# A change to a kernel

A Trainium2 kernel in Tile. Each change is traced through the code before it is run; then its result is given, and at the end why.

## The inputs

From the reference program:

~~~python
D_MODEL = 2048
BATCH = 1
SEQ = 512
DEPTH = 1
HEAD_DIM = 128
N_HEADS_SB = 8
N_HEADS_DSA = 8
N_IDX_HEADS = 16
IDX_DIM = 64
TOPK_MAX = 256
D_FF = 5632
CONV_WIDTH = 3
N_BUCKETS = 32
MAX_DISTANCE = 128
Q_BLOCK = 128
EPS = 1e-6
W_SB = N_HEADS_SB * HEAD_DIM
W_DSA = N_HEADS_DSA * HEAD_DIM
IN_SIZES = (W_SB, W_SB, W_SB, W_DSA, W_DSA, W_DSA,
            N_IDX_HEADS * IDX_DIM, IDX_DIM, N_IDX_HEADS, D_MODEL, D_MODEL)
P_IN = 3 * W_SB + 3 * W_DSA + N_IDX_HEADS * IDX_DIM + IDX_DIM + N_IDX_HEADS + 2 * D_MODEL
kernel_name = 'hybrid_stickbreak_dsa_convffn_block'
_drawn_inputs = setup_inputs
def setup_inputs(seed: int = 0) -> dict:
    key = jax.random.key(seed)
    ks = jax.random.split(key, 20)
    f32 = jnp.float32
    def nrm(k, shape, fan_in):
        return jax.random.normal(k, shape, f32) * fan_in ** -0.5
    return {
        'x': jax.random.normal(ks[0], (BATCH, SEQ, D_MODEL), f32),
        'c': jax.random.normal(ks[1], (BATCH, D_MODEL), f32),
        'w_ada': 0.5 * nrm(ks[2], (DEPTH, D_MODEL, 6 * D_MODEL), D_MODEL),
        'b_ada': 0.01 * jax.random.normal(ks[3], (DEPTH, 6 * D_MODEL), f32),
        'g_mix': 1.0 + 0.05 * jax.random.normal(ks[4], (DEPTH, D_MODEL), f32),
        'w_in': nrm(ks[5], (DEPTH, D_MODEL, P_IN), D_MODEL),
        'w_o_sb': nrm(ks[6], (DEPTH, W_SB, D_MODEL), W_SB),
        'w_o_dsa': nrm(ks[7], (DEPTH, W_DSA, D_MODEL), W_DSA),
        'w_out': nrm(ks[8], (DEPTH, D_MODEL, D_MODEL), D_MODEL),
        'rel_bias': 0.5 * jax.random.normal(ks[9], (N_BUCKETS, N_HEADS_DSA), f32),
        'g_ffn': 1.0 + 0.05 * jax.random.normal(ks[10], (DEPTH, D_MODEL), f32),
        'w_gate': nrm(ks[11], (DEPTH, D_MODEL, D_FF), D_MODEL),
        'w_up': nrm(ks[12], (DEPTH, D_MODEL, D_FF), D_MODEL),
        'conv_w': nrm(ks[13], (DEPTH, CONV_WIDTH, D_FF), CONV_WIDTH),
        'conv_b': 0.01 * jax.random.normal(ks[14], (DEPTH, D_FF), f32),
        'w_down': nrm(ks[15], (DEPTH, D_FF, D_MODEL), D_FF),
        'g_final': 1.0 + 0.05 * jax.random.normal(ks[16], (D_MODEL,), f32),
    }
def setup_inputs(seed=0):
    import zlib
    import numpy as np
    out = dict(_drawn_inputs(seed))
    spreads = {}
    factors = {'b_ada': 5.336, 'g_mix': 5.743, 'rel_bias': 4.001, 'g_ffn': 3.661, 'conv_b': 25.533}
    for name, (base, spread) in spreads.items():
        noise = np.random.default_rng([zlib.crc32(name.encode()), seed]).standard_normal(out[name].shape)
        drawn = base * np.exp(spread * noise) if base else spread * noise
        out[name] = __import__('jax').numpy.asarray(drawn.astype(out[name].dtype))
    for name, factor in factors.items():
        out[name] = (out[name] * factor).astype(out[name].dtype)
    return out
~~~

## The kernel

This version passes the check below. Parts that the changes do not touch are left out, as marked.

~~~python
import math
from contextlib import ExitStack
import numpy as np
import concourse.bass as bass
import concourse.tile as tile
from concourse import mybir
from concourse._compat import with_exitstack
from concourse.masks import make_identity
F32 = mybir.dt.float32
F32R = mybir.dt.float32r
AF = mybir.ActivationFunctionType
OP = mybir.AluOpType
S = 512
D = 2048
KT = D // 128
TT = S // 128
HD = 128
NH = 8
NIX = 16
DIX = 64
NSEL = 128
DFF = 5632
FT = DFF // 128
NB = 32
EPS = 1e-6
C_QSB, C_KSB, C_VSB = 0, 1024, 2048
C_QDS, C_KDS, C_VDS = 3072, 4096, 5120
C_QIX, C_KIX, C_GSB, C_GDS = 6144, 7168, 7248, 9296
SH1, SC1, GT1, SH2, SC2, GT2 = range(6)
FILL = -3.3e38
CAUSAL = -3.0e38
# ... lines 32 to 37 stand in the diff
    half = NB // 2
    nf = np.maximum(n, 1).astype(np.float32)
    big = half + (np.log(nf / np.float32(half)) / np.float32(math.log(128 / half)) * np.float32(NB - half)).astype(np.int32)
    b = np.where(n < half, n, np.minimum(big, NB - 1))
    return (np.arange(NB)[:, None] == b[None, :]).astype(np.float32)
@with_exitstack
def block_kernel(ctx, tc, x, c, w_ada, b_ada, g_mix, w_in, w_o_sb, w_o_dsa, w_out, rel_bias,
                 g_ffn, w_gate, w_up, conv_w, conv_b, w_down, g_final, buckets, out, dbg=None):
    nc = tc.nc
    x, w_ada, w_in, w_o_sb, w_o_dsa, w_out = x[0], w_ada[0], w_in[0], w_o_sb[0], w_o_dsa[0], w_out[0]
    w_gate, w_up, conv_w, w_down, out = w_gate[0], w_up[0], conv_w[0], w_down[0], out[0]
    def pool(name, bufs, space=None):
        kw = {} if space is None else {"space": space}
        return ctx.enter_context(tc.tile_pool(name=name, bufs=bufs, **kw))
    const = pool("const", 1)
    small = pool("small", 8)
    slots = pool("slots", NSLOT)
    wraw = pool("wraw", 3)
    araw = pool("araw", 2)
    wsp = pool("wsp", 3)
    psum = pool("psum", 8, bass.MemoryType.PSUM)
    dram = pool("dram", 1, bass.MemoryType.DRAM)
    ctx.enter_context(tc.manual_schedule())
    def T(dt=F32):
        return slots.tile([128, 512], dt, tag="slot", name="slot")
    def ps():
        return psum.tile([128, 512], F32, tag="ps", name="ps")
    def dump(name, ap):
# ... lines 66 to 75 stand in the diff
    def advance(q, n=1):
        while q and n > 0:
            try:
                next(q[0])
                n -= 1
            except StopIteration:
                q.pop(0)
    def drain(q):
        while q:
            advance(q)
    def load(spec):
        w, k0, nk, c0, nn, kind = spec
        raw = wraw.tile([128, 1024], F32, tag="raw", name="raw")
        r = raw[:, 0:nk * nn]
        (nc.scalar if kind is True else nc.sync).dma_start(r.rearrange("p (k n) -> p k n", n=nn),
                          w[128 * k0:128 * (k0 + nk), c0:c0 + nn].rearrange("(k p) n -> p k n", p=128))
        return r
    def convert(r, spec):
        h = wsp.tile([128, 1792], F32R, tag="wh", name="wh")
        l = wsp.tile([128, 1792], F32R, tag="wl", name="wl")
        nn = spec[4]
        if spec[5] != "seven":
            h, l = h[:, 0:r.shape[1]], l[:, 0:r.shape[1]]
            nc.scalar.copy(h, r)
            (nc.gpsimd if spec[5] else nc.vector).tensor_sub(l, r, h.bitcast(F32))
            yield h.rearrange("p (k n) -> p k n", n=nn), l.rearrange("p (k n) -> p k n", n=nn)
            return
        r = r.rearrange("p (q k n c) -> p q k n c", q=2, k=2, n=2)
        a11, a12, a21, a22 = r[:, :, 0, 0], r[:, :, 1, 0], r[:, :, 0, 1], r[:, :, 1, 1]
        sm = araw.tile([128, 1024], F32, tag="araw", name="sums").rearrange("p (q s c) -> p q s c", q=2, s=4)
        s1, s2, s3, s4 = (sm[:, :, i] for i in range(4))
        h = h.rearrange("p (q s c) -> p q s c", q=2, s=7)
        l = l.rearrange("p (q s c) -> p q s c", q=2, s=7)
        r2 = r.rearrange("p q k n c -> p q k (n c)")
        def parts(d, src):
            a = h[:, :, d].rearrange("p q s c -> p q (s c)")
            nc.scalar.copy(a, src)
            nc.vector.tensor_sub(l[:, :, d].rearrange("p q s c -> p q (s c)"), src, a.bitcast(F32))
        nc.gpsimd.tensor_sub(s3, a11, a21)
        nc.gpsimd.tensor_sub(s2, a22, s3)
        nc.gpsimd.tensor_sub(s4, a12, s2)
        nc.vector.tensor_add(s1, a21, a22)
        parts(slice(0, 1), r2[:, :, 0, 0:128])
# ... lines 119 to 144 stand in the diff
    rows = T()[:, 0:128]
    cv = const.tile([128, KT], F32, name="cv")
    nc.sync.dma_start(cv, c[0].rearrange("(p k) -> p k", k=KT))
# ... lines 148 to 168 stand in the diff
    nc.vector.memset(ones, 1.0)
    cst = T()
    nc.vector.memset(cst[:, 0:128], -1.0)
    nc.gpsimd.affine_select(out=cst[:, 128:256], in_=cst[:, 0:128], pattern=[[-1, 128]],
                            compare_op=OP.is_ge, fill=0.0, base=0, channel_multiplier=1)
    nc.vector.memset(cst[:, 384:512], 0.0)
    nc.gpsimd.affine_select(out=cst[:, 256:384], in_=cst[:, 384:512], pattern=[[1, 128]],
                            compare_op=OP.is_gt, fill=-2.0 ** 100, base=0, channel_multiplier=-1)
    ones_r = const.tile([128, 128], F32R, name="ones_r")
    nc.vector.tensor_copy(ones_r, cst[:, 0:128])
    tri_r = const.tile([128, 128], F32R, name="tri_r")
    nc.vector.tensor_copy(tri_r, cst[:, 128:256])
    past_r = const.tile([128, 128], F32R, name="past_r")
    nc.vector.tensor_copy(past_r, cst[:, 256:384])
    ident_r = const.tile([128, 128], F32R, name="ident_r")
    nc.vector.tensor_copy(ident_r, ident)
    mask = const.tile([128, 1280], F32, name="mask")
    moff = [0, 128, 384, 768]
    nc.gpsimd.memset(mask[:, 0:128], 0.0)
    nc.gpsimd.affine_select(out=mask[:, 0:128], in_=mask[:, 0:128], pattern=[[-1, 128]], compare_op=OP.is_ge,
                            fill=NEG, base=0, channel_multiplier=1)
    c_act = const.tile([128, KT], F32, name="c_act")
    nc.scalar.activation(c_act, cv, AF.Silu)
    vecs = const.tile([128, 128], F32, name="vecs")
    pv = ps()
    nc.tensor.transpose(pv[:, 0:128], rows, ident)
    nc.vector.tensor_copy(vecs, pv[:, 0:128])
    def mm3(o, sh, sl, mh, ml, start, stop, skip=False):
        nc.tensor.matmul(o, lhsT=sh, rhs=mh, start=start, stop=False, skip_group_check=skip)
        nc.tensor.matmul(o, lhsT=sh, rhs=ml, start=False, stop=False, skip_group_check=skip)
        nc.tensor.matmul(o, lhsT=sl, rhs=mh, start=False, stop=stop, skip_group_check=skip)
    def proj_t(w, c0, nt, acts, done, k0=0, k1=KT, width=128, early=False):
        st = {}
        def go(h, l, kk, nk):
            if kk == k0:
                st["b"] = [ps() for _ in range(nt)]
            for k in range(kk, kk + nk):
                ah, al = acts[k]
                for n in range(nt):
                    c = slice(n * width, (n + 1) * width)
                    mm3(st["b"][n][0:width, :], h[:, k - kk, c], l[:, k - kk, c], ah, al, k == k0, k == k1 - 1)
            if kk + nk == k1:
                done(st["b"])
        for kk in range(k0, k1, 4):
            nk = min(4, k1 - kk)
            U(w, kk, nk, c0, nt * width, lambda h, l, kk=kk, nk=nk: go(h, l, kk, nk), early)
    def proj_n(w, c0, acts, done):
        st = {}
        def go(h, l, kk):
            if kk == 0:
                st["b"] = [ps() for _ in range(2)]
            for k in range(kk, kk + 4):
                ah, al = acts[k]
                for t in range(TT):
                    s = slice(128 * t, 128 * (t + 1))
                    o = st["b"][t // 2][:, 256 * (t % 2):256 * (t % 2) + 256]
                    mm3(o, ah[:, s], al[:, s], h[:, k - kk, :], l[:, k - kk, :], k == 0 and t % 2 == 0, k == KT - 1 and t % 2 == 1, True)
            if kk + 4 == KT:
                done(st["b"])
        for kk in range(0, KT, 4):
            U(w, kk, 4, c0, 256, lambda h, l, kk=kk: go(h, l, kk))
    PRODUCTS = ((0, 0), (1, 1), (6, 2), (2, 6), (3, 3), (4, 4), (5, 5))
    def right_factors(f0, f1, put):
        t12, t34 = T(), T()
        a, b = slice(0, 256), slice(256, 512)
# ... lines 234 to 238 left out
        nc.scalar.copy(one[:, a], f0[:, a])
        nc.vector.tensor_sub(one[:, b], f0[:, a], one[:, a].bitcast(F32))
        res = [(one[:, a], one[:, b])]
        for t in (f1, t12, t34):
            h, l = T(F32R), T(F32R)
            nc.scalar.copy(h, t)
            nc.vector.tensor_sub(l, t, h.bitcast(F32))
            res += [(h[:, a], l[:, a]), (h[:, b], l[:, b])]
        put.append(res)
    def seven_products(banks, h, l, q, right, first, last):
        for i, (a, b) in enumerate(PRODUCTS):
            mh, ml = right[b]
            mm3(banks[i // 2][:, 256 * (i % 2):256 * (i % 2) + 256], h[:, q, a], l[:, q, a], mh, ml,
                first and i % 2 == 0, last and (i % 2 == 1 or i == 6), True)
    def combine(banks):
        P = [banks[i // 2][:, 256 * (i % 2):256 * (i % 2) + 256] for i in range(7)]
        c0, c1, w = T(), T(), T()
        a, b = slice(0, 256), slice(256, 512)
        nc.scalar.copy(w[:, a], P[0])
        nc.vector.tensor_add(w[:, b], P[5], w[:, a])
        nc.vector.tensor_add(c0[:, a], P[1], w[:, a])
# ... lines 260 to 262 left out
        nc.vector.tensor_add(c0[:, b], P[2], w[:, b])
        nc.vector.tensor_add(c1[:, b], P[4], c1[:, b])
        return c0, c1
    def proj_seven(ws, factors, before=None):
        st = [None] * len(ws)
        def go(h, l, i, k0):
            if k0 == 0:
                st[i] = [ps() for _ in range(4)]
            for q in range(2):
                m = k0 // 2 + q
                seven_products(st[i], h, l, q, factors[m], m == 0, m == KT // 2 - 1)
            if k0 + 4 == KT:
                ws[i][2](st[i])
        for k0 in range(0, KT, 4):
            if before is not None:
                F(lambda k0=k0: before(k0))
            for i, (w, c0, _) in enumerate(ws):
                US(w, k0, c0, lambda h, l, i=i, k0=k0: go(h, l, i, k0))
    def split(src, scale=1.0):
        h, l = T(F32R), T(F32R)
        nc.scalar.activation(h, src, AF.Copy, scale=scale)
        if scale == 1.0:
            nc.vector.tensor_sub(l, src, h.bitcast(F32))
        else:
            nc.vector.scalar_tensor_tensor(l, src, scale, h.bitcast(F32), op0=OP.mult, op1=OP.subtract)
        return h, l
    modv = const.tile([128, 96], F32, name="modv")
    def ada_step(acc, raw, k0, nk):
        for k in range(nk):
            s = c_act[:, k0 + k:k0 + k + 1]
            if k0 + k == 0:
                nc.vector.tensor_scalar(acc, raw[:, k, :], s, None, op0=OP.mult)
            else:
                nc.vector.scalar_tensor_tensor(acc, raw[:, k, :], s, acc, op0=OP.mult, op1=OP.add)
    def ada(vec, c0, cn):
        nk = 1024 // cn
        col = vec * D + c0
        acc = T()[:, 0:cn]
        pend = []
        def get(k0):
            raw = araw.tile([128, 1024], F32, tag="araw", name="araw").rearrange("p (k n) -> p k n", n=cn)
            nc.sync.dma_start(raw, wav[:, k0:k0 + nk, col:col + cn])
            pend.append((k0, raw))
        get(0)
        get(nk)
        while pend:
            k0, raw = pend.pop(0)
            ada_step(acc, raw, k0, nk)
            if k0 + 2 * nk < KT:
                get(k0 + 2 * nk)
            yield
        yield
        ada_end(vec, c0, cn, acc)
        yield
    fin = []
    def ada_end(vec, c0, cn, acc):
        p = ps()
        n = cn // 128
        for i in range(n):
            nc.tensor.matmul(p[:, i:i + 1], lhsT=acc[:, 128 * i:128 * (i + 1)], rhs=ones[:, 0:1], start=True, stop=True)
        j = vec * KT + c0 // 128
        nc.vector.tensor_add(modv[:, j:j + n], p[:, 0:n], vecs[:, j:j + n])
    smix = const.tile([128, KT], F32, name="smix")
    sffn = const.tile([128, KT], F32, name="sffn")
    def rstd_of(ssq, n):
        m = small.tile([128, n], F32, tag="rs", name="rs_m")
        nc.vector.tensor_scalar(m, ssq, 1.0 / D, EPS, op0=OP.mult, op1=OP.add)
        sq = small.tile([128, n], F32, tag="rs", name="rs_q")
        nc.scalar.activation(sq, m, AF.Sqrt)
        y = small.tile([128, n], F32, tag="rs", name="rs_y")
        nc.vector.reciprocal(y, sq)
        u = small.tile([128, n], F32, tag="rs", name="rs_u")
        nc.vector.tensor_mul(u, y, y)
        nc.vector.tensor_mul(u, u, m)
        nc.vector.tensor_scalar(u, u, -0.5, 1.5, op0=OP.mult, op1=OP.add)
        r = small.tile([128, n], F32, tag="rs", name="rs_r")
        nc.vector.tensor_mul(r, y, u)
        return r
    def spread(r):
        pb = ps()
        for t in range(TT):
            dg = T()[:, 0:128]
            nc.vector.tensor_scalar(dg, ident, r[:, t:t + 1], None, op0=OP.mult)
            nc.tensor.matmul(pb[:, 128 * t:128 * (t + 1)], lhsT=ones, rhs=dg, start=True, stop=True)
        rb = T()
        nc.vector.tensor_copy(rb, pb)
        return rb
    def modulate(tiles, rb, put):
        us = {}
        def first(i):
            src, s, _ = tiles[i]
            us[i] = T()
            nc.vector.scalar_tensor_tensor(us[i], src, s, rb, op0=OP.mult, op1=OP.mult)
        first(0)
        for i, (_, _, sh) in enumerate(tiles):
            u = us.pop(i)
            h, l = T(F32R), T(F32R)
            nc.scalar.activation(h, u, AF.Identity, bias=sh)
            if i + 1 < len(tiles):
                first(i + 1)
            if i % 2:
                nc.scalar.activation(u, u, AF.Identity, bias=sh)
                nc.gpsimd.tensor_sub(l, u, h.bitcast(F32))
# ... lines 366 to 459 stand in the diff
            nc.tensor.transpose(pw[:, 16 * t:16 * (t + 1)], wix[:, 128 * t:128 * (t + 1)], ident[0:16, 0:16])
        wq = const.tile([128, TT, NIX], F32, name="wq")
        nc.vector.tensor_copy(wq, pw[:, 0:64].rearrange("p (t h) -> p t h", h=NIX))
        for i in range(1, TT):
            n = 128 * (i + 1)
            score = T()
            for hh in range(NIX):
                r = slice(64 * (hh % 2), 64 * (hh % 2) + 64)
                qh, ql = qix[hh // 2]
                q = slice(128 * i, 128 * (i + 1))
                p = ps()
                mm3(p[:, 0:n], qh[r, q], ql[r, q], kih[r, 0:n], kil[r, 0:n], True, True)
                t = T()
                nc.scalar.activation(t[:, 0:n], p[:, 0:n], AF.Relu)
                if hh == 0:
                    nc.vector.tensor_scalar(score[:, 0:n], t[:, 0:n], wq[:, i, 0:1], None, op0=OP.mult)
                else:
                    nc.vector.scalar_tensor_tensor(score[:, 0:n], t[:, 0:n], wq[:, i, hh:hh + 1], score[:, 0:n],
                                                   op0=OP.mult, op1=OP.add)
                if hh % 4 == 3:
                    yield
            nc.gpsimd.affine_select(out=score[:, 128 * i:n], in_=score[:, 128 * i:n], pattern=[[-1, 128]],
                                    compare_op=OP.is_ge, fill=CAUSAL, base=0, channel_multiplier=1)
            back.insert(0, top_keys(i, score))
    def top_keys(i, score):
        n = 128 * (i + 1)
        for k in range(NSEL // 8):
            m8 = small.tile([128, 8], F32, tag="m8", name="m8")
            nc.vector.max(out=m8, in_=score[:, 0:n])
            nc.vector.match_replace(out=score[:, 0:n], in_to_replace=m8, in_values=score[:, 0:n], imm_value=FILL)
            if k % 2 == 1:
                yield
        nc.vector.tensor_scalar(mask[:, moff[i]:moff[i] + n], score[:, 0:n], FILL, NEG, op0=OP.not_equal, op1=OP.mult)
    skew = []
    def distances():
        rb_s = const.tile([NB, NH], F32, name="rb_s")
        nc.sync.dma_start(rb_s, rel_bias)
        rev_d = dram.tile([NH, TAB], F32, name="rev_d")
        for a in range(0, TAB, 320):
            bk = T()[0:NB, 0:320]
            nc.sync.dma_start(bk, buckets[:, a:a + 320])
            p = ps()
# ... lines 502 to 505 left out
            yield
        for hd in range(NH):
            sk = dram.tile([128, TAB + 1], F32, name=f"skew{hd}")
            src = rev_d[hd:hd + 1, :]
            nc.sync.dma_start(sk[:, 0:TAB], bass.AP(tensor=src.tensor, offset=src.offset, ap=[[0, 128], [1, TAB]]))
            skew.append(sk)
            yield
# ... lines 513 to 517 left out
    def split_three(u):
        h, l = three(F32R), three(F32R)
        for a, b, c, w in zip(h, l, u, WIDTH):
# ... lines 521 to 524 left out
    def pv_mm(v, ah, al):
        o = ps()
        for j in range(TT):
            for m, (s, w) in enumerate(((v[0], ah), (v[0], al), (v[1], ah))):
                nc.tensor.matmul(o[:, 128 * j:512], lhsT=s[j], rhs=seg(w, j), start=j == 0 and m == 0, stop=j == TT - 1 and m == 2)
        t = T()
        nc.scalar.copy(t, o)
        od = dram.tile([128, 512], F32, name=f"o{len(o_d)}")
        nc.scalar.dma_start(od, t)
        o_d.append(od)
    o_d = []
    def sb_head(q, k, v, hd):
        qh, ql = q
        kh, kl = k
        z = [None] * TT
        uf = three()
        for j in (2, 3, 1, 0):
            n = 512 - 128 * j
            z[j] = ps()
            kk, qq = slice(128 * j, 128 * j + 128), slice(128 * j, 512)
            mm3(z[j][:, 0:n], kh[:, kk], kl[:, kk], qh[:, qq], ql[:, qq], True, True)
            nc.scalar.activation(seg(uf, j), z[j][:, 0:n], AF.Abs)
        for i in (2, 1, 0):
            t = uf[i][:, 0:WIDTH[i]]
            nc.scalar.activation(t, t, AF.Exp, scale=-1.0)
            nc.scalar.activation(t, t, AF.Ln, bias=1.0)
        for j in (2, 3, 1, 0):
            t = seg(uf, j)
            nc.vector.scalar_tensor_tensor(t, z[j][:, 0:512 - 128 * j], 0.0, t, op0=OP.max, op1=OP.add)
            nc.gpsimd.affine_select(out=t[:, 0:128], in_=t[:, 0:128], pattern=[[1, 128]], compare_op=OP.is_gt,
                                    fill=0.0, base=0, channel_multiplier=-1)
        sp = split_three(uf)
        yield
        yield
        af = three()
        for j in reversed(range(TT)):
            n = 512 - 128 * j
            nc.tensor.matmul(z[j][:, 0:128], lhsT=ident_r, rhs=past_r, start=False, stop=False, skip_group_check=True)
            for m, w in enumerate(sp):
                nc.tensor.matmul(z[j][:, 0:n], lhsT=tri_r, rhs=seg(w, j), start=False, stop=j == TT - 1 and m == 1,
                                 skip_group_check=True)
            for jj in range(j + 1, TT):
                for m, w in enumerate(sp):
                    nc.tensor.matmul(z[j][:, 128 * (jj - j):n], lhsT=ones_r, rhs=seg(w, jj), start=False,
                                     stop=jj == TT - 1 and m == 1, skip_group_check=True)
            nc.scalar.activation(seg(af, j), z[j][:, 0:n], AF.Exp)
        ah, al = split_three(af)
        yield
        yield
        pv_mm(v, ah, al)
        yield
    def ds_head(q, k, v, hd):
        qh, ql = q
# ... lines 578 to 582 left out
        for i in range(TT):
# ... lines 584 to 586 left out
        yield
        for i in range(TT):
            n = 128 * (i + 1)
            bm = seg(bms, 3 - i)
            p = ps()
            qq = slice(128 * i, 128 * i + 128)
            mm3(p[:, 0:n], qh[:, qq], ql[:, qq], kh[:, 0:n], kl[:, 0:n], True, True)
            mx = small.tile([128, 1], F32, tag="sm", name="mx")
            nc.vector.tensor_tensor_reduce(out=bm, in0=p[:, 0:n], in1=bm, scale=1.0, scalar=CAUSAL,
                                           op0=OP.add, op1=OP.max, accum_out=mx)
            nx = small.tile([128, 1], F32, tag="sm", name="nx")
            nc.vector.tensor_scalar(nx, mx, -1.0, None, op0=OP.mult)
            sm = small.tile([128, 1], F32, tag="sm", name="sum")
            nc.scalar.activation(bm, bm, AF.Exp, bias=nx, accum_out=sm)
            rc = small.tile([128, 1], F32, tag="sm", name="rc")
            nc.vector.reciprocal(rc, sm)
            nc.vector.tensor_scalar(bm, bm, rc, None, op0=OP.mult)
        yield
        yield
        ah, al = three(F32R), three(F32R)
        for j in range(TT):
            p = ps()
            n = 512 - 128 * j
            for i in range(j, TT):
                nc.tensor.transpose(p[:, 128 * (i - j):128 * (i - j) + 128], seg(bms, 3 - i)[:, 128 * j:128 * j + 128], ident)
            nc.scalar.copy(seg(ah, j), p[:, 0:n])
            nc.vector.tensor_sub(seg(al, j), p[:, 0:n], seg(ah, j).bitcast(F32))
        yield
        yield
        pv_mm(v, ah, al)
        yield
    def heads(cols, head):
        for pr in range(NH // 2):
            cq, ck, cvv = (c + 256 * pr for c in cols)
            st = {}
            def q_done(banks, st=st):
                st["q"] = [split(p, HD ** -0.5) for p in banks]
            def k_done(banks, st=st):
                st["k"] = [split(p) for p in banks]
            def v_done(banks, st=st, pr=pr):
                v = [split(p) for p in banks]
                for e in range(2):
                    vs = tuple([v[j // 2][m][:, 256 * (j % 2) + 128 * e:256 * (j % 2) + 128 * e + 128] for j in range(TT)]
# ... lines 630 to 639 stand in the diff
    F(lambda: back.append(distances()))
    F(lambda: back.extend(ada(v, 512 * g, 512) for v in (GT1, SC2, SH2) for g in range(4)))
    F(lambda: rate.__setitem__(0, 2))
    heads((C_QSB, C_KSB, C_VSB), sb_head)
    heads((C_QDS, C_KDS, C_VDS), ds_head)
    sg_d = {}
    def gate_done(tiles, n):
        for u, p in enumerate(tiles):
            t = T()
            nc.scalar.activation(t, p, AF.Sigmoid)
            sg_d[n + u] = dram.tile([128, 512], F32, name=f"sg{n + u}")
            nc.scalar.dma_start(sg_d[n + u], t)
    def gate_col(n):
        return (C_GSB if n < KT else C_GDS) + 128 * (n % KT)
    PLAIN = 4
    rf = []
    def hidden_factors():
        for m in range(KT // 2):
            f = []
            for h, l in hT[2 * m:2 * m + 2]:
                f.append(T())
                (nc.vector if len(f) == 1 else nc.gpsimd).tensor_add(f[-1], h.bitcast(F32), l.bitcast(F32))
            right_factors(f[0], f[1], rf)
            yield
    F(lambda: front.append(hidden_factors()))
    for i in range(PLAIN):
        proj_t(w_in, gate_col(2 * i), 2, hT, lambda b, n=2 * i: gate_done(b, n))
    def plain_done():
        while len(rf) < 4:
            advance(front)
        drain(back)
    F(plain_done)
    def hidden_rest(k0):
        while len(rf) < min(KT // 2, k0 // 2 + 4):
            advance(front)
        if len(rf) == KT // 2:
            hT.clear()
    todo = [(w_in, gate_col(n), lambda b, n=n: gate_done(combine(b), n)) for n in range(2 * PLAIN, 2 * KT, 2)]
# ... lines 678 to 682 left out
    def outputs():
        rf.clear()
        for n, od in enumerate(o_d):
            t = T()
            nc.sync.dma_start(t, od)
            (o_sb if n < NH else o_ds).append(split(t))
    F(outputs)
    def p_done(banks, n, second):
        for u, p in enumerate(banks):
            t = T()
            nc.sync.dma_start(t, sg_d[n + u + (KT if second else 0)])
# ... lines 694 to 696 left out
            else:
                mg.append(t)
    F(lambda: rate.__setitem__(0, 1))
    F(lambda: back.extend([conv_vectors()] + [ada(GT2, 512 * g, 512) for g in range(4)]))
    for n in range(0, KT, 2):
        proj_t(w_o_sb, 128 * n, 2, o_sb, lambda b, n=n: p_done(b, n, False), k1=NH)
        proj_t(w_o_dsa, 128 * n, 2, o_ds, lambda b, n=n: p_done(b, n, True), k1=NH)
    def merged_parts():
        nc.vector.scalar_tensor_tensor(sffn, modv[:, SC2 * KT:SC2 * KT + KT], 1.0, vecs[:, 112:128], op0=OP.add, op1=OP.mult)
        for m in mg:
            mT.append(split(m))
        mg.clear()
    F(merged_parts)
    x1T = []
    sq2 = mask[:, 0:512]
    def out_done(banks, n0):
        for u, p in enumerate(banks):
            d = n0 + u
            xt = T()
            nc.sync.dma_start(xt, xT_d[d])
            y = T()
            nc.vector.scalar_tensor_tensor(y, p, modv[:, GT1 * KT + d:GT1 * KT + d + 1], xt, op0=OP.mult, op1=OP.add)
            if d == 0:
                nc.scalar.activation(sq2, y, AF.Square)
            else:
                sq = T()
                nc.scalar.activation(sq, y, AF.Square)
                (nc.vector if d > 12 else nc.gpsimd).tensor_add(sq2, sq2, sq)
            x1T.append(y)
    for n0 in range(0, KT, 2):
        proj_t(w_out, 128 * n0, 2, mT, lambda b, n0=n0: out_done(b, n0))
    h2 = []
    x1_d = {}
    cvec = const.tile([128, 176], F32, name="cvec")
    def second_norm():
        pb = ps()
        for t in range(TT):
            nc.tensor.matmul(pb[:, t:t + 1], lhsT=sq2[:, 128 * t:128 * (t + 1)], rhs=ones[:, 0:1], start=True, stop=True)
        ss2 = const.tile([128, TT], F32, name="ss2")
        nc.vector.tensor_copy(ss2, pb[:, 0:TT])
        r2 = rstd_of(ss2, TT)
        for n in range(4):
            for t in range(TT):
                x1_row(n, t)
        rb2 = spread(r2)
        h2_gen.append(factors_two(rb2))
    h2_gen = []
    def factors_two(rb2):
        us = {}
        def first(d):
# ... lines 747 to 784 left out
    F(lambda: drain(back))
# ... lines 786 to 797 left out
    def gate_up(f0):
# ... lines 799 to 802 left out
        def u_done(banks):
            drain(front)
# ... lines 805 to 816 left out
    acc = {}
# ... lines 818 to 843 left out
        acc[t, n] = T()
        nc.vector.tensor_mul(acc[t, n], p, gt2b[n])
    def y_rest(t, n):
        a = acc[t, n]
        (nc.vector if n > 1 else nc.gpsimd).tensor_add(a, a, x1n.pop((t, n)))
        junk = T()
        nc.scalar.activation(junk, a, AF.Square, accum_out=ssf[:, t, n:n + 1])
# ... lines 851 to 862 left out
    banks = {}
    held = []
# ... lines 865 to 902 left out
    for half in range(2):
        F(lambda half=half: x1_load(half))
# ... lines 905 to 909 left out
def kernel(**inputs):
# ... lines 911 to 915 left out
    args = [nc.dram_tensor(n, a.shape, mybir.dt.from_np(a.dtype), kind="ExternalInput").ap() for n, a in arrays.items()]
    args.append(nc.dram_tensor("out_0_dram", (1, S, D), F32, kind="ExternalOutput").ap())
# ... lines 918 to 921 left out
~~~

## The check

Each version is built for the chip and then run in the instruction-level simulator with its race detector on. The run must end, and the outputs must be finite and agree with the reference within bounds. A version can fail by a data race, a semaphore race, a deadlock, NaN or inf, wrong values, a read of memory that it has not written, or a refusal by the build. The simulator fills memory that was never written with NaN and refuses most reads of bytes that still belong to an earlier tile. Tile gives a tile its slot at its first write; tiles of one tag take their slots in the order in which the code first writes them, while other ready work may be reordered; a deadlock over slots is found when the kernel is built.

## Change 1, to the kernel above

~~~diff
--- before.py
+++ after.py
@@ -32,6 +32,7 @@
 NEG = -1.0e30
 TAB = 640
 NSLOT = 67
+AHEAD = 10
 def bucket_table():
     d = 511 - np.arange(TAB)
     n = np.maximum(d, 0)
@@ -66,10 +67,13 @@
         if dbg is not None:
             dbg(name, ap)
     steps = []
+    units, raws, parts, more, at = [], [], [], [], [0]
     def U(w, k0, nk, c0, nn, fn, early=False):
         steps.append(((w, k0, nk, c0, nn, early), fn))
+        units.append(steps[-1][0])
     def US(w, k0, c0, fn):
         steps.append(((w, k0, 4, c0, 256, "seven"), fn))
+        units.append(steps[-1][0])
     def F(fn):
         steps.append((None, fn))
     front, back, rate = [], [], [1]
@@ -119,26 +123,26 @@
         parts(slice(1, 3), r2[:, :, 1, :])
         yield h, l
         parts(slice(3, 7), sm.rearrange("p q s c -> p q (s c)"))
+    def ahead():
+        while len(parts) < min(at[0] + 3, len(units)):
+            n = len(parts)
+            while len(raws) < min(n + 2, len(units)):
+                raws.append(load(units[len(raws)]))
+            more.append(convert(raws[n], units[n]))
+            parts.append(next(more[-1]))
+            raws[n] = None
     def run():
-        units = [s for s, _ in steps if s is not None]
-        raws, parts, more, i = [], [], [], 0
         for spec, fn in steps:
             if spec is None:
                 fn()
                 continue
-            while len(parts) < min(i + 3, len(units)):
-                n = len(parts)
-                while len(raws) < min(n + 2, len(units)):
-                    raws.append(load(units[len(raws)]))
-                more.append(convert(raws[n], units[n]))
-                parts.append(next(more[-1]))
-                raws[n] = None
-            if i == 0:
+            ahead()
+            if at[0] == 0:
                 drain(more)
-            fn(*parts[i])
+            fn(*parts[at[0]])
             drain(more)
-            parts[i] = None
-            i += 1
+            parts[at[0]] = None
+            at[0] += 1
             advance(front)
             advance(back, rate[0])
     xn = [[T() for _ in range(4)] for _ in range(TT)]
@@ -148,21 +152,22 @@
     nc.sync.dma_start(rows[0:96, :], b_ada[0].rearrange("(a p) -> a p", p=128))
     nc.sync.dma_start(rows[96:112, :], g_mix[0].rearrange("(a p) -> a p", p=128))
     nc.sync.dma_start(rows[112:128, :], g_ffn[0].rearrange("(a p) -> a p", p=128))
-    GROUPS = [(0, 2), (2, 4), (4, 8), (8, 12), (12, 16)]
+    for g in range(4):
+        for t in range(TT):
+            nc.sync.dma_start(xn[t][g], x[128 * t:128 * (t + 1), 512 * g:512 * (g + 1)])
+    GROUPS = [(0, 1), (1, 2), (2, 4), (4, 6), (6, 8), (8, 10), (10, 12), (12, 14), (14, 15), (15, 16)]
     wav = w_ada.rearrange("(p k) n -> p k n", k=KT)
-    first_cols = [(vec, k0, k1, k, 512 // (128 * (k1 - k0))) for k0, k1 in GROUPS for vec in (SC1, SH1)
-                  for k in range(0, KT, 512 // (128 * (k1 - k0)))]
+    wav2 = w_ada.rearrange("(p k) (v n) -> p k v n", k=KT, v=6)
+    first_cols = [(k0, k1, k, 2 // (k1 - k0)) for k0, k1 in GROUPS for k in range(0, KT, 2 // (k1 - k0))]
     first_raw = []
     def first_load(n):
         while len(first_raw) < min(n, len(first_cols)):
-            vec, k0, k1, k, nk = first_cols[len(first_raw)]
-            raw = T().rearrange("p (k n) -> p k n", k=nk)
-            nc.sync.dma_start(raw, wav[:, k:k + nk, vec * D + 128 * k0:vec * D + 128 * k1])
+            k0, k1, k, nk = first_cols[len(first_raw)]
+            raw = T().rearrange("p (k v n) -> p k v n", k=nk, v=2)
+            for i in range(nk):
+                nc.sync.dma_start(raw[:, i], wav2[:, k + i, SH1:SC1 + 1, 128 * k0:128 * k1])
             first_raw.append(raw)
-    first_load(16)
-    for t in range(TT):
-        for g in range(4):
-            nc.sync.dma_start(xn[t][g], x[128 * t:128 * (t + 1), 512 * g:512 * (g + 1)])
+    first_load(AHEAD)
     ident = const.tile([128, 128], F32, name="ident")
     make_identity(nc, ident)
     ones = const.tile([128, 128], F32, name="ones")
@@ -366,94 +371,149 @@
             else:
                 nc.vector.scalar_tensor_tensor(l, u, sh, h.bitcast(F32), op0=OP.add, op1=OP.subtract)
             put.append((h, l))
-    ssq = const.tile([128, TT, 4], F32, name="ssq")
-    for t in range(TT):
+    hT, xT, xr, xT_d = [], [], [], []
+    rb1 = []
+    modv2 = modv[:, 0:2 * KT].rearrange("p (v a) -> p v a", v=2)
+    def first_norm():
+        nc.scalar.preload_act_table_set("sqrt_and_others")
+        ssq = const.tile([128, TT, 4], F32, name="ssq")
         for g in range(4):
-            junk = T()
-            nc.scalar.activation(junk, xn[t][g], AF.Square, accum_out=ssq[:, t, g:g + 1])
+            for t in range(TT):
+                junk = T()
+                nc.scalar.activation(junk, xn[t][g], AF.Square, accum_out=ssq[:, t, g:g + 1])
+            if g == 3:
+                ss1 = const.tile([128, TT], F32, name="ss1")
+                nc.vector.tensor_reduce(out=ss1, in_=ssq, op=OP.add, axis=mybir.AxisListType.X)
+                r1 = rstd_of(ss1, TT)
+            for d in range(4 * g, 4 * g + 4):
+                pt = ps()
+                for t in range(TT):
+                    nc.tensor.transpose(pt[:, 128 * t:128 * (t + 1)], xn[t][g][:, 128 * (d % 4):128 * (d % 4) + 128], ident)
+                xT.append(T())
+                if d % 2:
+                    nc.vector.tensor_copy(xT[d], pt)
+                else:
+                    nc.scalar.copy(xT[d], pt)
+        xn.clear()
+        rb1.append(spread(r1))
+    def scaled(d):
+        xr.append(T())
+        (nc.vector if d < 2 else nc.gpsimd).tensor_mul(xr[d], xT[d], rb1[0])
+    fin = []
     def first_ada():
-        for n, (vec, k0, k1, k, nk) in enumerate(first_cols):
-            first_load(n + 10)
+        for n, (k0, k1, k, nk) in enumerate(first_cols):
+            first_load(n + AHEAD)
             if k == 0:
-                acc = T()[:, 0:128 * (k1 - k0)]
+                acc = T()[:, 0:256 * (k1 - k0)].rearrange("p (v n) -> p v n", v=2)
             ada_step(acc, first_raw[n], k, nk)
             first_raw[n] = None
             if k + nk == KT:
-                fin.append((vec, 128 * k0, 128 * (k1 - k0), acc))
+                fin.append(acc)
             yield
-    back.append(first_ada())
-    def group_ready():
-        while len(fin) < 2:
+    def hidden(k0, k1):
+        while not fin:
             advance(back)
-    group_ready()
-    ss1 = const.tile([128, TT], F32, name="ss1")
-    nc.vector.tensor_reduce(out=ss1, in_=ssq, op=OP.add, axis=mybir.AxisListType.X)
-    rb1 = spread(rstd_of(ss1, TT))
-    hT = []
-    xT_d = []
-    def hidden(k0, k1):
-        for _ in range(2):
-            ada_end(*fin.pop(0))
+        acc = fin.pop(0)
+        n = k1 - k0
+        p = ps()
+        for v in range(2):
+            for i in range(n):
+                nc.tensor.matmul(p[:, v * n + i:v * n + i + 1], lhsT=acc[:, v, 128 * i:128 * (i + 1)], rhs=ones[:, 0:1], start=True, stop=True)
+        nc.vector.tensor_add(modv2[:, :, k0:k1], p[:, 0:2 * n].rearrange("p (v a) -> p v a", v=2),
+                             vecs[:, 0:2 * KT].rearrange("p (v a) -> p v a", v=2)[:, :, k0:k1])
         nc.vector.scalar_tensor_tensor(smix[:, k0:k1], modv[:, SC1 * KT + k0:SC1 * KT + k1], 1.0,
                                        vecs[:, 96 + k0:96 + k1], op0=OP.add, op1=OP.mult)
-        pts = []
         for d in range(k0, k1):
-            pt = ps()
-            for t in range(TT):
-                nc.tensor.transpose(pt[:, 128 * t:128 * (t + 1)], xn[t][d // 4][:, 128 * (d % 4):128 * (d % 4) + 128], ident)
-            pts.append(pt)
-        modulate([(pt, smix[:, d:d + 1], modv[:, SH1 * KT + d:SH1 * KT + d + 1]) for d, pt in zip(range(k0, k1), pts)], rb1, hT)
-        for d, pt in zip(range(k0, k1), pts):
-            xt = T()
-            nc.scalar.copy(xt, pt)
-            xd = dram.tile([128, 512], F32, name=f"xT{d}")
-            nc.scalar.dma_start(xd, xt)
-            xT_d.append(xd)
-    FIRST = [(C_QIX + 256 * i, 2, 128) for i in range(4)] + [(C_KIX, 1, 80), (C_QSB, 2, 128)]
-    part = {}
-    late = []
-    def keep(c0, width, first):
-        def evac(banks):
-            for n, p in enumerate(banks):
-                if first:
-                    part[c0, n] = T()
-                    nc.scalar.copy(part[c0, n][0:width, :], p[0:width, :])
-                else:
-                    a = part[c0, n][0:width, :]
-                    if n:
-                        t = T()[0:width, :]
-                        nc.scalar.copy(t, p[0:width, :])
-                        nc.gpsimd.tensor_add(a, a, t)
-                    else:
-                        nc.vector.tensor_add(a, a, p[0:width, :])
-        def done(banks):
-            late.append(lambda: evac(banks))
-            if len(late) > 1:
-                late.pop(0)()
-        return done
-    hidden(*GROUPS[0])
-    rate[0] = 6
+            s, b = smix[:, d:d + 1], modv[:, SH1 * KT + d:SH1 * KT + d + 1]
+            h, l, u = T(F32R), T(F32R), xr[d]
+            nc.scalar.activation(h, u, AF.Identity, scale=s, bias=b)
+            nc.scalar.activation(u, u, AF.Identity, scale=s, bias=b)
+            nc.vector.tensor_sub(l, u, h.bitcast(F32))
+            xr[d] = None
+            hT.append((h, l))
+    FIRST = [(C_QIX, 512, [(2, 256, 128, False), (3, 384, 128, False), (0, 0, 128, True), (1, 128, 128, True)]),
+             (C_QIX + 512, 512, [(6, 256, 128, False), (7, 384, 128, False), (4, 0, 128, True), (5, 128, 128, True)]),
+             (C_QSB, 256, [("q0", 0, 128, False), ("q1", 128, 128, False)]),
+             (C_KIX, 80, [("kw", 0, 80, True)]),
+             (C_KSB, 256, [("k0", 0, 128, False), ("k1", 128, 128, False)])]
+    part, late = {}, []
+    def evac(key, p, gi, w):
+        if gi == 0:
+            part[key] = T()
+            nc.scalar.copy(part[key][0:w, :], p)
+        elif key in (2, 6, "q0", "k0"):
+            nc.vector.tensor_add(part[key], part[key], p)
+        else:
+            t = T()
+            nc.scalar.copy(t, p)
+            nc.gpsimd.tensor_add(part[key], part[key], t)
+    def first_go(h, l, gi, tiles):
+        k0, k1 = GROUPS[gi]
+        for key, off, w, stay in tiles:
+            if not stay:
+                p = ps()[0:w, :]
+            elif gi == 0:
+                p = part[key] = ps()[0:w, :]
+            else:
+                p = part[key]
+            for k in range(k0, k1):
+                mm3(p, h[:, k - k0, off:off + w], l[:, k - k0, off:off + w], *hT[k],
+                    k == 0 if stay else k == k0, k == KT - 1 if stay else k == k1 - 1)
+            if late:
+                evac(*late.pop())
+            if not stay:
+                late.append((key, p, gi, w))
+    def paced(gi, i):
+        if gi + 1 < len(GROUPS):
+            last = sum(16 // (2 // (b - a)) for a, b in GROUPS[:gi + 2])
+            while seen[0] < last - max(0, len(FIRST) - 2 - i) * (last - base[gi + 1]) // (len(FIRST) - 1):
+                advance(back)
+                seen[0] += 1
+    ahead_of = 1
+    base = [sum(16 // (2 // (b - a)) for a, b in GROUPS[:g]) for g in range(len(GROUPS) + 1)]
+    def start():
+        nonlocal rate
+        rate[0] = 0
+        first_norm()
+        ahead()
+        drain(more)
+        for d in range(KT):
+            scaled(d)
+        back.append(first_ada())
+        hidden(*GROUPS[0])
+    F(start)
+    seen = [base[1]]
     for gi, (k0, k1) in enumerate(GROUPS):
-        for c0, nt, width in FIRST:
-            if c0 == FIRST[-1][0] and gi + 1 < len(GROUPS):
-                F(group_ready)
+        for i, (c0, nn, tiles) in enumerate(FIRST):
+            if i == len(FIRST) - ahead_of and gi + 1 < len(GROUPS):
                 F(lambda g=gi + 1: hidden(*GROUPS[g]))
-            proj_t(w_in, c0, nt, hT, keep(c0, width, gi == 0), k0, k1, width, True)
-    F(lambda: (rate.__setitem__(0, 1), late.pop()()))
+            U(w_in, k0, k1 - k0, c0, nn, lambda h, l, gi=gi, tiles=tiles: first_go(h, l, gi, tiles), True)
+            F(lambda gi=gi, i=i: paced(gi, i))
+    def first_end():
+        rate[0] = 1
+        while late:
+            evac(*late.pop())
+        for d in range(KT):
+            xT_d.append(dram.tile([128, 512], F32, name=f"xT{d}"))
+            nc.scalar.dma_start(xT_d[d], xT[d])
+        xT.clear()
+    F(first_end)
     ix = {}
     def indexer():
-        qix = []
-        for n in range(8):
-            qix.append(split(part.pop((C_QIX + 256 * (n // 2), n % 2))))
-            if n == 3:
+        qix = [None] * 8
+        for n in (0, 1, 4, 5, "kw", 2, 3, 6, 7):
+            if n == "kw":
+                pk = part.pop(n)
+                kih, kil = T(F32R), T(F32R)
+                for r in (0, 64):
+                    nc.scalar.copy(kih[r:r + 64, :], pk[0:64, :])
+                    nc.vector.tensor_sub(kil[r:r + 64, :], pk[0:64, :], kih[0:64, :].bitcast(F32))
+                wix = T()[0:16, :]
+                nc.scalar.mul(wix, pk[64:80, :], (NIX ** -0.5) * (DIX ** -0.5))
+                del pk
                 yield
-        pk = part.pop((C_KIX, 0))
-        kih, kil = T(F32R), T(F32R)
-        for r in (0, 64):
-            nc.scalar.copy(kih[r:r + 64, :], pk[0:64, :])
-            nc.vector.tensor_sub(kil[r:r + 64, :], pk[0:64, :], kih[0:64, :].bitcast(F32))
-        wix = T()[0:16, :]
-        nc.scalar.mul(wix, pk[64:80, :], (NIX ** -0.5) * (DIX ** -0.5))
+            else:
+                qix[n] = split(part.pop(n))
         yield
         pw = ps()
         for t in range(TT):
@@ -630,10 +690,10 @@
                                for m in range(2))
                     front.append(head(st["q"][e], st["k"][e], vs, 2 * pr + e))
             if cq == C_QSB:
-                F(lambda qd=q_done: qd([part.pop((C_QSB, n)) for n in range(2)]))
+                F(lambda qd=q_done, kd=k_done: (qd([part.pop(f"q{n}") for n in range(2)]), kd([part.pop(f"k{n}") for n in range(2)])))
             else:
                 proj_t(w_in, cq, 2, hT, q_done)
-            proj_t(w_in, ck, 2, hT, k_done)
+                proj_t(w_in, ck, 2, hT, k_done)
             proj_n(w_in, cvv, hT, v_done)
     F(lambda: nc.scalar.preload_act_table_set("natural_log_exp_and_others"))
     F(lambda: front.append(indexer()))
~~~

### Trace

1. The diff, hunk by hunk:
   - `AHEAD = 10` replaces the literal lookaheads. `NSLOT = 67` stays.
   - `units, raws, parts, more, at` move out of `run`; `U` and `US` append to `units`.
   - `ahead()` is split out of `run()` (tags raw, wh, wl).
   - The x loads go before the w_ada loads. `GROUPS` grows from 5 to 10 entries, and w_ada tiles now carry SH1 and SC1 together.
   - `first_norm`, `scaled`, `hidden`, `first_go`, `evac`, `paced`, `start` and `first_end` replace the first phase. `xT` and `xr` use slots; five projection tiles stay in PSUM.
   - `indexer` reads 0, 1, 4, 5 and "kw" from PSUM and takes the tiles in a new order.
   - The first pair of `heads` drops its K projection, since q and k both come from `part`.

2. Names. `parts` inside `convert` is a local function, so the outer list is untouched there. `nonlocal rate` binds `block_kernel`'s list. `start` runs from `steps` before the first unit and calls `ahead()`, and `run` then finds three parts ready. Closes.

3. Shapes of the w_ada path. A group of width 1 has nk = 2 and raw 2·2·128 = 512 columns; width 2 has nk = 1 and 1·2·256 = 512. `acc` is [128, 2, 128n], the shape of `raw[:, k, :]`. `modv2[:, :, k0:k1]` gives v=0 to SH1 and v=1 to SC1, the order of `SH1:SC1+1` and of the b_ada rows in `vecs`. Correct.

4. Pacing: does `hidden` find its `acc`? `base` is 0, 8, 16, 32, … 112, 120, 128. `start` advances 8 times, and `seen` is 8. For gi=0, `last` is 16: after units 0, 1, 2, 3 `seen` is 10, 12, 14, 16, and `hidden` runs before unit 4. For gi=8 it ends at 128; gi=9 is skipped. `rate[0] = 0` stops other advances. Every group is complete.

5. PSUM: do eight banks suffice? Stay keys 0, 1, 4, 5, "kw" hold five. One bank waits in `late`, `first_go` writes another, and `hidden` uses one between units: at most eight. Stay tiles own whole banks, with start at k=0 and stop at k=15. Non-stay tiles start and stop per group and are summed in SBUF. Evacuation is by scalar or vector; gpsimd adds only SBUF tiles. The first `indexer` advance releases all five. Closes.

6. Slots in the first phase. With d hidden rows done: xT 16, xr 16−d, hT 2d, parts 8, raws up to 10, acc 1. At d=14 that is 16+2+28+8+10+1 = 65, one transient beside it. At d=15 no load is left beyond 128, so raws are at most 8. It fits in 67, narrowly.

7. The dropped K projection moves work relative to the front queue. Each unit runs `fn`, then `advance(front)`, then `advance(back, 2)`. Before, the units after the first phase were K 1–4, V 5–8, next Q 9–12. After the change they are V 1–4, next Q 5–8, next K 9–12. Is the indexer also shorter? Its yields are one at "kw", one after the loop and four for each i=1, 2, 3: fourteen, as before. Advances 3–6 do i=1, 7–10 do i=2, 11–14 do i=3. The indexer did not move, but the next pair's `q_done` came four units forward, from unit 12 to unit 8.

8. Count the old version at unit 12, counting each tile from first write to last access.
   - hT 32, kih/kil 2, q 4, k 4, v 4, next q 4 = 50.
   - qix: i=3 has finished hh 0–3, so qix[0] and qix[1] are dead: 12, giving 62.
   - Score of i=3, score of i=2 in `top_keys`, score of i=1 (its mask write is still pending behind `top_keys(2)`), and the paused `ada` acc: 4, giving 66. One `t` makes 67.
   
   That equals `NSLOT` exactly, so the count agrees with the passing constant.

9. Count the new version at unit 8.
   - hT 32, still needed by later projections.
   - qix 16: i=2 is in progress and i=3 will read all of it.
   - kih/kil 2.
   - q 4 and k 4 from the `F`, v 4 from unit 4. The heads wait in `front` behind the indexer, so these 12 live.
   - Score of i=2, begun in advance 7: 1. Score of i=1: `back.insert(0, top_keys(i, score))` came in advance 7 and needs nine advances at two per unit: 1.
   - `ada`'s acc: `distances` is spent by unit 6, where the first `ada` starts and is then pushed behind `top_keys`: 1.
   
   Sum 65. `q_done` at unit 8 does `[split(p, HD ** -0.5) for p in banks]`, four more F32R tiles: 69 against 67 slots.

10. Can reordering rescue it? Suppose `top_keys(1)` and the `ada` run ahead and free their two slots. The four q tiles then fit: 32+16+2+12+4+1 = 67, full. The next first write in code order includes `t = T()` for `nc.scalar.activation(t[:, 0:n], p[:, 0:n], AF.Relu)` of hh=4, i=2. It needs a 68th. Score 2 dies only after the adds of hh 4–15, which need `t`. qix and kih/kil die only in i=3, after i=2 on these same tiles. q, k, v and next q die in heads queued behind the indexer, whose own tiles are first written after this `t`. hT dies after later projections, whose splits are also later first writes. No holder can release before `t` is written, and `t` cannot be written before one releases.

11. Could `q_done` tiles or hT be fewer? `split` opens `T(F32R), T(F32R)` per bank, and every slot is [128, 512] of one tag, so partial use saves nothing. `xT` is already sent out by `first_end`, and the eight SBUF parts are popped. Nothing is double counted.

12. Remaining places, briefly. `kil` reads `pk` in PSUM and `kih[0:64]` in SBUF, one PSUM input, which the Trainium skill allows for VectorE. `xT_d` is filled by `first_end` before `out_done` reads it.

13. Weighing: values, banks and the first phase's slots hold. The slot cycle of steps 9 and 10 depends on no timing and survives the most favourable reordering. The forecast is a deadlock over the "slot" tag, which the build should find before anything runs.

Verdict before the run: it deadlocks (chance of passing: 8 in 100).

### Result

The version deadlocked.

~~~text
DeadlockException: Deadlock detected!
Tile slot_2797 (needed by I-2799, InstActivation from kernel.py::288) is waiting for a slot of tag 'slot' (without tag= or offset=, a tile's tag is its name) of pool 'slots' (bufs=67); all of that tag's slots are held by slot_1116, slot_1117, slot_1121, slot_1122, slot_1314, slot_1315, slot_1319, slot_1320, slot_1512, slot_1513, slot_1517, slot_1518, slot_1719, slot_1720, slot_1724, slot_1725, slot_1904, slot_1905, slot_2030, slot_2031, slot_2179, slot_2180, slot_2183, slot_2184, slot_2187, slot_2188, slot_2191, slot_2192, slot_2251, slot_2252, slot_2255, slot_2256, slot_2259, slot_2260, slot_ [cut]
Tile raw_2983 (needed by I-2984, InstDMACopy from kernel.py::94) is waiting for a slot of tag 'raw' (without tag= or offset=, a tile's tag is its name) of pool 'wraw' (bufs=3); all of that tag's slots are held by raw_2763, raw_2841, raw_2913.
Tile ps_2880 (needed by I-2881, InstMatmult from kernel.py::202) is waiting for a slot of tag 'ps' (without tag= or offset=, a tile's tag is its name) of pool 'psum' (bufs=8); all of that tag's slots are held by ps_2561, ps_2801, ps_2808, ps_2815, ps_2822, ps_2847, ps_2848, ps_2873.
If the tiles on a line above must be live at the same time, raise bufs= for their tag or give some of them another tag.
  line 978, in kernel: with tile.TileContext(nc) as tc:
~~~

## Trying a fix

Step 9 found it: its 65 slots plus two from `q_done`'s first split fill bufs=67; slot_2797, at line 288, is the second split's `h`. The holder list is cut. A repair must supply the four queue rounds lost with the K units.

~~~diff
--- before.py
+++ after.py
@@ -692,4 +692,5 @@
             if cq == C_QSB:
                 F(lambda qd=q_done, kd=k_done: (qd([part.pop(f"q{n}") for n in range(2)]), kd([part.pop(f"k{n}") for n in range(2)])))
+                F(lambda: [(advance(front), advance(back, rate[0])) for _ in range(4)])
             else:
                 proj_t(w_in, cq, 2, hT, q_done)
~~~

At the next `q_done` eleven front advances are past, as in the passing version: `qix` holds 12, the total is 66, and one `t` makes 67. Taking K early costs four slots only while few are live; at the first `v_done` the count is 65, or 66 with `t`. The added rounds also release the five PSUM tiles before V. Later queue positions match the old ones. The margin is zero, and a fault hidden in the unrun first phase remains possible. Chance of passing: 83 in 100.

The patched version passed the check.

The patched version passed in the build and the simulator; it was not run on a chip. The patch cures the slot fault: the next `q_done` again comes after eleven front advances, with the early K projection kept. Four rounds of `indexer` and `distances` now come in the code with no projection unit between them. The try's sentence that a repair must supply these rounds is too strict: the message also names more `bufs=` or another tag, and neither was tried. The pass confirms that 67 slots suffice; it does not confirm each count in the forecast.

## Why change 1 failed

The rule that decides, stated with the check, is that Tile gives slots in code order of first writes within a tag, so the split's `h` must be placed before every later first write of the tag, and no `qix` tile dies until later ones, the Relu `t` tiles of i=2 among them, are placed. Before the change, the four units of the first K projection protected these lines: their queue advances brought `indexer` into i=3, with two `qix` pairs dead, before the next `q_done`.

On a chip. The build stops while the instructions are being ordered, so no program exists and nothing reaches a chip.

The trace in hindsight. Steps 7 to 9 decided it: the dropped K projection lets the next `q_done` land in the indexer's i=2, and step 9's sum holds.

Step 10's order is right: hh=4 of i=2 belongs to advance 8, made after unit 8's `q_done`. But the build did not reach the case it supposes, with two slots freed and the Relu `t` waiting: it stopped earlier, in `split`, and 67 was reached without a `t`.

The pass of the patched version agrees with step 8. With the four rounds put back, unit 8 has the front position that unit 12 had, and 67 slots are enough.

Lines 502 to 505, in `distances`, and 513 to 517, just after its printed part, are left out; that `ada` has started by unit 6, and so its one slot in step 9 and in the try's totals, rests on them. The verdict does not: without that slot the sum of step 9 is 64, and four more tiles still pass 67.

To carry over. When a change adds, removes or moves units that advance interleaved generators, recount the live tiles of the shared tag at the unit where the next producer now lands, with the generators at their new positions.
